# A change to a kernel

A Trainium2 kernel in Tile. Each change is traced through the code before it is run; then its result is given, and at the end why.

## The inputs

From the reference program:

~~~python
D_MODEL = 1024
BATCH = 1
SEQ = 256
DEPTH = 2
DEC_BATCH = 1
DEC_SEQ = 512
PAST_LEN = 128
HEAD_DIM = 64
N_HEADS = D_MODEL // HEAD_DIM
N_HEADS_NA = N_HEADS // 4
N_HEADS_DIL = N_HEADS - N_HEADS_NA
D_NA = N_HEADS_NA * HEAD_DIM
D_DIL = N_HEADS_DIL * HEAD_DIM
GRID_W = 64
NA_ROWS = 8
NA_COLS = 16
NA_Q_COLS = 16
NA_K_COLS = NA_Q_COLS + NA_COLS
DIL_PATTERNS = ((128, 1), (512, 4), (2048, 16))
DIL_BLOCK = 64
N_EXPERTS = 16
EXPERT_FF = D_MODEL
CAPACITY_FACTOR = 2
RMS_EPS = 1e-6
kernel_name = 'hybrid_na_dilated_ec_encoder'
_drawn_inputs = setup_inputs
def setup_inputs(seed: int = 0) -> dict:
    key = jax.random.key(seed)
    ks = jax.random.split(key, 14)
    f32 = jnp.float32
    nrm = jax.random.normal
    return {
        'x_prompt': nrm(ks[0], (BATCH, SEQ, D_MODEL), f32),
        'x_sample': nrm(ks[1], (DEC_BATCH, DEC_SEQ, D_MODEL), f32),
        'norm1': 1.0 + 0.01 * nrm(ks[2], (DEPTH, D_MODEL), f32),
        'w_in': nrm(ks[3], (DEPTH, D_MODEL, 3 * D_MODEL), f32) * D_MODEL ** -0.5,
        'rpb': 0.1 * nrm(ks[4], (DEPTH, N_HEADS_NA, 2 * NA_ROWS - 1, 2 * NA_COLS - 1), f32),
        'gain_na': 1.0 + 0.01 * nrm(ks[5], (DEPTH, D_NA), f32),
        'gain_dil': 1.0 + 0.01 * nrm(ks[6], (DEPTH, D_DIL), f32),
        'w_out': nrm(ks[7], (DEPTH, D_MODEL, D_MODEL), f32) * D_MODEL ** -0.5,
        'norm2': 1.0 + 0.01 * nrm(ks[8], (DEPTH, D_MODEL), f32),
        'w_router': nrm(ks[9], (DEPTH, D_MODEL, N_EXPERTS), f32) * D_MODEL ** -0.5,
        'w_gate': nrm(ks[10], (DEPTH, N_EXPERTS, D_MODEL, EXPERT_FF), f32) * D_MODEL ** -0.5,
        'w_up': nrm(ks[11], (DEPTH, N_EXPERTS, D_MODEL, EXPERT_FF), f32) * D_MODEL ** -0.5,
        'w_down': nrm(ks[12], (DEPTH, N_EXPERTS, EXPERT_FF, D_MODEL), f32) * EXPERT_FF ** -0.5,
        'final_norm': 1.0 + 0.01 * nrm(ks[13], (D_MODEL,), f32),
    }
def setup_inputs(seed=0):
    import zlib
    import numpy as np
    out = dict(_drawn_inputs(seed))
    spreads = {}
    factors = {'norm1': 2.983, 'gain_na': 6.731, 'gain_dil': 5.375, 'norm2': 5.581, 'final_norm': 5.495}
    for name, (base, spread) in spreads.items():
        noise = np.random.default_rng([zlib.crc32(name.encode()), seed]).standard_normal(out[name].shape)
        drawn = base * np.exp(spread * noise) if base else spread * noise
        out[name] = __import__('jax').numpy.asarray(drawn.astype(out[name].dtype))
    for name, factor in factors.items():
        out[name] = (out[name] * factor).astype(out[name].dtype)
    return out
~~~

## The kernel

This version passes the check below. Parts that the changes do not touch are left out, as marked.

~~~python
from contextlib import ExitStack
import numpy as np
import concourse.bass as bass
import concourse.tile as tile
from concourse import mybir
F32 = mybir.dt.float32
F32R = mybir.dt.float32r
U32 = mybir.dt.uint32
AF = mybir.ActivationFunctionType
OP = mybir.AluOpType
AX = mybir.AxisListType
D = 1024
KT = D // 128
DEPTH = 2
HEADS = 16
DH = 64
NA_HEADS = 4
EXPERTS = 16
FF = 1024
EPS = 1e-6
SP, SS = 256, 512
NTOK = SS + SP
# ... lines 23 to 28 stand in the diff
class Stream:
# ... lines 30 to 36 stand in the diff
        first = len(self.raw)
        self.raw += [(g, i) for i in range(parts)]
        return first
    def prefetch(self, n):
        while self.loaded < min(n, len(self.load)):
            pool, src, parts, _ = self.load[self.loaded]
            t = pool.tile([128, parts * 2048], F32, name="raw")
# ... lines 44 to 63 stand in the diff
def drain(*gens):
    for g in gens:
        for _ in g:
            pass
def weave(main, side, share):
    due = 0.0
    for c in main:
        due += c * share
        while due > 0:
            d = next(side, None)
            if d is None:
                due = float("-inf")
            else:
                due -= d
        yield c
    yield from side
class Kernel:
    def __init__(self, ctx, tc, a):
        self.ctx, self.tc, self.nc, self.a = ctx, tc, tc.nc, a
        nc = self.nc
        self.const = ctx.enter_context(tc.tile_pool(name="const", bufs=1))
        self.dram = ctx.enter_context(tc.tile_pool(name="dram", bufs=1, space=bass.MemoryType.DRAM))
        self.hilo = ctx.enter_context(tc.tile_pool(name="hilo", bufs=3))
        ctx.enter_context(tc.manual_schedule())
        self.ident = self.const.tile([128, 128], F32, name="ident")
        nc.scalar.dma_start(self.ident, a["ident"])
        self.half = self.const.tile([128, 16], F32, name="half")
        nc.gpsimd.memset(self.half, -0.5)
        self.gcol = self.const.tile([128, DEPTH, KT], F32, name="gcol")
        nc.gpsimd.dma_start(self.gcol, a["gains"])
        self.wr = self.const.tile([128, DEPTH, KT, EXPERTS], F32, name="wr")
        nc.gpsimd.dma_start(self.wr, a["w_router"])
        self.xres = self.dram.tile([NTOK, D], F32, name="xres")
        self.table = self.dram.tile([NTOK, D], F32, name="table")
        self.ws = Stream(nc, self.hilo)
    def psum(self, tag, shape=(128, 512)):
        return self.pp.tile(list(shape), F32, name=tag, bufs=1 if tag in ("av", "o") else 2)
    def x_rows(self, l, tr, t):
        if l == 0:
            return self.a["x_sample" if tr == 0 else "x_prompt"][t * 128:(t + 1) * 128]
        r = tr * SS + t * 128
        return self.xres[r:r + 128]
    def rstd(self, pool, ss, n, scale):
        nc = self.nc
        v = pool.tile([128, n], F32, name="var")
        nc.vector.tensor_scalar(v, ss, scale, EPS, op0=OP.mult, op1=OP.add)
        r = pool.tile([128, n], F32, name="rstd")
        nc.gpsimd.tensor_tensor(r, v, self.half[:, :n], op=OP.pow)
        return r
    def bcast(self, pool, row, name):
        t = pool.tile([128, D], F32, name=name)
        self.nc.gpsimd.dma_start(t, bass.AP(tensor=row.tensor, offset=row.offset, ap=[[0, 128], [1, D]]))
        return t
    def norm_tile(self, pool, x, g, out):
        nc = self.nc
        ss = pool.tile([128, 1], F32, name="ss")
        nc.scalar.activation(out, x, AF.Square, accum_out=ss)
        r = self.rstd(pool, ss, 1, 1.0 / D)
# ... lines 122 to 128 stand in the diff
            x = pool.tile([128, D], F32, name="x", bufs=2)
            nc.scalar.dma_start(x, self.x_rows(l, tr, t))
            h = pool.tile([128, D], F32, name="xn", bufs=T)
            self.norm_tile(pool, x, g, h)
            xn.append(h)
            yield 0.1
        for k in range(KT):
# ... lines 136 to 142 stand in the diff
    def project(self, first, T, pool, hT, qk, vs):
# ... lines 144 to 150 stand in the diff
                out = [pool.tile([128, S], F32R, name=f"qk{j}", bufs=2) for j in range(4)]
                for a in range(2):
                    p = self.psum("pj")[:, :S]
                    for k in range(KT):
# ... lines 155 to 182 stand in the diff
        for k in range(KT):
# ... lines 184 to 335 stand in the diff
        for t in range(T):
            h = pool.tile([128, D], F32, name="h2", bufs=2)
            self.norm_tile(pool, xo[:, t, :], g, h)
            r = tr * SS + t * 128
            nc.gpsimd.dma_start(self.table[r:r + 128], h)
            yield 0.1
            for b in range(2):
                p = self.psum("tp")
                for k in range(4):
                    nc.tensor.transpose(p[:, k * 128:(k + 1) * 128], h[:, (4 * b + k) * 128:(4 * b + k + 1) * 128],
                                        self.ident)
                dst = hT[:, 4 * b:4 * b + 4, t * 128:(t + 1) * 128]
                src = p.rearrange("p (k c) -> p k c", k=4)
                if b:
                    nc.scalar.activation(dst, src, AF.Copy)
                else:
                    nc.vector.tensor_copy(dst, src)
                yield 0.45
        lg = self.psum("o", (128, T, EXPERTS))
        for t in range(T):
            for k in range(KT):
                nc.tensor.matmul(lg[:, t, :], hT[:, k, t * 128:(t + 1) * 128], self.wr[:, l, k, :],
                                 start=k == 0, stop=k == KT - 1)
            yield 1.7
        mx = pool.tile([128, T], F32, name="rmx")
        nc.vector.tensor_reduce(mx, lg, axis=AX.X, op=OP.max)
        e = pool.tile([128, T, EXPERTS], F32, name="re")
        nc.vector.tensor_tensor(e, lg, mx[:, :, None].to_broadcast([128, T, EXPERTS]), op=OP.subtract)
        nc.scalar.activation(e, e, AF.Exp)
        sm = pool.tile([128, T], F32, name="rsm")
        nc.vector.tensor_reduce(sm, e, axis=AX.X, op=OP.add)
        nc.vector.reciprocal(sm, sm)
        nc.vector.tensor_mul(e, e, sm[:, :, None].to_broadcast([128, T, EXPERTS]))
        yield 1.0
        p = self.psum("tp")
        for t in range(T):
            nc.tensor.transpose(p[:EXPERTS, t * 128:(t + 1) * 128], e[:, t, :], self.ident)
        aff = pool.tile([EXPERTS, S], F32, name="aff")
        nc.vector.tensor_copy(aff, p[:EXPERTS, :S])
        yield 0.5
        gv, iv = route
        c0, n = (0, CAP_S) if tr == 0 else (CAP_S, CAP_P)
        ix = pool.tile([EXPERTS, n], U32, name="ix")
        for i in range(n // 8):
            v = gv[:, c0 + 8 * i:c0 + 8 * i + 8]
            nc.vector.max(v, aff)
            nc.vector.max_index(ix[:, 8 * i:8 * i + 8], v, aff)
            nc.vector.match_replace(aff, v, aff, -1.0)
            yield 0.1
        nc.vector.tensor_scalar(iv[:, c0:c0 + n], ix, float(tr * SS), None, op0=OP.add)
        yield 0.1
    def experts(self, l, first, pool, gT, iT):
        nc = self.nc
        xT, sil, hT = {}, {}, {}
        def gather(e):
            x = pool.tile([CAP, D], F32, name="xe", bufs=2)
            nc.gpsimd.indirect_dma_start(out=x, out_offset=None, in_=self.table,
                                         in_offset=bass.IndirectOffsetOnAxis(ap=iT[:, e:e + 1], axis=0))
            return x
        def flip(x, name):
            hi = pool.tile([128, KT, CAP], F32R, name=name + "h", bufs=2 if name == "x" else 1)
            lo = pool.tile([128, KT, CAP], F32R, name=name + "l", bufs=2 if name == "x" else 1)
            for b in range(2):
                p = self.pp.tile([128, 4, CAP], F32, name="tp", bufs=2)
                for k in range(4):
                    c = (4 * b + k) * 128
                    nc.tensor.transpose(p[:, k, :], x[:, c:c + 128], self.ident[:CAP, :CAP])
                s = slice(4 * b, 4 * b + 4)
                nc.scalar.activation(hi[:, s, :], p, AF.Copy)
                nc.vector.tensor_sub(lo[:, s, :], p, hi[:, s, :].bitcast(F32))
            return hi, lo
        def product(c, x, ps):
            for i in range(4):
                hi, lo = self.ws.get(c + i)
                for kk in range(2):
                    k = 2 * i + kk
                    for w, (y, a) in enumerate(((x[0], hi), (x[0], lo), (x[1], hi))):
                        for b in range(2):
                            o = kk * D + b * 512
                            nc.tensor.matmul(ps[b], y[:, k, :], a[:, o:o + 512], start=k == 0 and w == 0,
                                             stop=k == KT - 1 and w == 2)
                yield i
        def acc(tag):
            return [self.pp.tile([CAP, 512], F32, name=tag + str(b)) for b in range(2)]
        xe = {0: gather(0)}
        xT[0] = flip(xe.pop(0), "x")
        c = first
        ups = None
        for e in range(EXPERTS + 1):
            if e < EXPERTS:
                gp = acc("g")
                if e + 1 < EXPERTS:
                    xe[e + 1] = gather(e + 1)
                for i in product(c, xT[e], gp):
                    if i == 0 and e > 0:
                        hT[e - 1] = flip(hid, "h")
                c += 4
                sl = pool.tile([CAP, FF], F32, name="sil", bufs=1)
                for b in range(2):
                    nc.scalar.activation(sl[:, b * 512:(b + 1) * 512], gp[b], AF.Silu)
            else:
                hT[e - 1] = flip(hid, "h")
            if e > 0:
                dp = acc("d")
                for i in product(c, hT[e - 1], dp):
                    if i == 1 and e + 1 < EXPERTS:
                        xT[e + 1] = flip(xe.pop(e + 1), "x")
                c += 4
                y = pool.tile([CAP, D], F32, name="ye", bufs=2)
                for b in range(2):
                    nc.scalar.activation(y[:, b * 512:(b + 1) * 512], dp[b], AF.Copy, scale=gT[:, e - 1:e])
                nc.gpsimd.indirect_dma_start(
                    out=self.xres, out_offset=bass.IndirectOffsetOnAxis(ap=iT[:, e - 1:e], axis=0),
                    in_=y, in_offset=None, compute_op=OP.add)
            elif EXPERTS > 1:
                xT[1] = flip(xe.pop(1), "x")
            if e < EXPERTS:
                up = acc("u")
                for i in product(c, xT[e], up):
                    pass
                c += 4
                hid = pool.tile([CAP, FF], F32, name="hid", bufs=1)
                for b in range(2):
                    s = slice(b * 512, (b + 1) * 512)
                    nc.vector.tensor_mul(hid[:, s], up[b], sl[:, s])
    def layer(self, l):
        nc, tc, a = self.nc, self.tc, self.a
        with ExitStack() as lay:
            small = lay.enter_context(tc.tile_pool(name="route", bufs=1))
            gv = small.tile([EXPERTS, CAP], F32, name="gv")
            iv = small.tile([EXPERTS, CAP], F32, name="iv")
            gT = small.tile([CAP, EXPERTS], F32, name="gT")
            iT = small.tile([CAP, EXPERTS], U32, name="iT")
# ... lines 469 to 494 stand in the diff
                nc.vector.tensor_copy(gT, p[:CAP, 0:EXPERTS])
                nc.vector.tensor_copy(iT, p[:CAP, EXPERTS:2 * EXPERTS])
            with ExitStack() as ex:
                self.pp = ex.enter_context(tc.tile_pool(name="pe", bufs=1, space=bass.MemoryType.PSUM,
                                                        reuse_waits="tile"))
                raw = ex.enter_context(tc.tile_pool(name="rawe", bufs=3, reuse_waits="tile"))
                act = ex.enter_context(tc.tile_pool(name="act", bufs=1, reuse_waits="tile"))
                order = [("w_gate", 0), ("w_up", 0)]
                for e in range(1, EXPERTS):
                    order += [("w_gate", e), ("w_down", e - 1), ("w_up", e)]
                order.append(("w_down", EXPERTS - 1))
                f = [self.ws.add(raw, a[n][l, e], 4, 2) for n, e in order]
                self.ws.prefetch(len(self.ws.load) - len(order) + 3)
                self.ws.convert(f[0] + 2)
                self.experts(l, f[0], act, gT, iT)
    def final(self):
        nc, tc = self.nc, self.tc
        with tc.tile_pool(name="fin", bufs=2, reuse_waits="tile") as pool:
            g = self.bcast(pool, self.a["final_norm"], "gf")
            for t in range(NTOK // 128):
                x = pool.tile([128, D], F32, name="x", bufs=3)
                nc.sync.dma_start(x, self.xres[t * 128:(t + 1) * 128])
                h = pool.tile([128, D], F32, name="xn", bufs=3)
                self.norm_tile(pool, x, g, h)
                o = self.a["y_sample"][t * 128:(t + 1) * 128] if t < SS // 128 else \
                    self.a["y_prompt"][t * 128 - SS:(t + 1) * 128 - SS]
                nc.scalar.dma_start(o, h)
def build(tc, aps):
    with ExitStack() as ctx:
        k = Kernel(ctx, tc, aps)
        for l in range(DEPTH):
            k.layer(l)
        k.final()
def alibi_slopes(n):
    import math
    def pow2(m):
        start = 2.0 ** (-8.0 / m)
        return [start ** (i + 1) for i in range(m)]
    if math.log2(n).is_integer():
        s = pow2(n)
    else:
        c = 2 ** int(math.floor(math.log2(n)))
        s = pow2(c) + pow2(2 * c)[0::2][:n - c]
    return np.asarray(s, dtype=np.float32)
def dilated_table():
    d = np.abs(np.arange(128)[:, None] - np.arange(TW)[None, :] + (SS - 128))
    c = (d <= 64).astype(np.int32) + ((d % 4 == 0) & (d <= 256)) + ((d % 16 == 0) & (d <= 1024))
    log = np.where(c > 0, np.log(np.maximum(c, 1)), 0.0).astype(np.float32)
    s = alibi_slopes(HEADS - NA_HEADS)
    b = -s[:, None, None] * d.astype(np.float32)[None] + log[None]
    return np.where(c[None] > 0, b, np.float32(BIG)).astype(np.float32)
def na_table(rpb):
    p, j = np.arange(128)[:, None], np.arange(TW)[None, :] - (SS - 128)
    ro = j // 64 - p // 64
    qc, kc = p % 64, j % 64
    w0 = np.clip(qc - 8, 0, 48)
    ok = (kc >= w0) & (kc < w0 + 16)
    t = rpb[:, :, np.clip(ro + 7, 0, 14), np.clip(kc - qc + 15, 0, 30)]
    out = np.full(t.shape, BIG, np.float32)
    out[:, :, ok] = t[:, :, ok]
    return out
def layout(i):
    A = {k: np.asarray(v) for k, v in i.items()}
    w = A["w_in"].reshape(DEPTH, KT, 128, 3 * D)
    units = np.empty((DEPTH, len(UNITS), 128, 2048), np.float32)
    for n, (kind, u) in enumerate(UNITS):
        if kind == "v":
            b = w[:, :, :, 2 * D + 256 * u:2 * D + 256 * (u + 1)].transpose(0, 2, 1, 3)
        else:
            b = np.stack([w[:, :, :, a * D + 128 * u:a * D + 128 * (u + 1)] for a in range(2)], 1)
            b = b.transpose(0, 3, 1, 2, 4)
        units[:, n] = b.reshape(DEPTH, 128, 2048)
    wo = A["w_out"].reshape(DEPTH, KT, 128, 4, 256).transpose(0, 3, 2, 1, 4).reshape(DEPTH, 4, 128, 2048)
    out = {
        "x_sample": A["x_sample"].reshape(SS, D), "x_prompt": A["x_prompt"].reshape(SP, D),
        "w_in": units, "w_out": wo,
        "tab_na": na_table(A["rpb"]), "tab_dil": dilated_table(),
        "ident": np.eye(128, dtype=np.float32),
        "norm1": A["norm1"], "norm2": A["norm2"], "final_norm": A["final_norm"].reshape(1, D),
        "gains": np.concatenate([A["gain_na"], A["gain_dil"]], 1).reshape(DEPTH, KT, 128).transpose(2, 0, 1),
        "w_router": A["w_router"].reshape(DEPTH, KT, 128, EXPERTS).transpose(2, 0, 1, 3),
    }
    for n in ("w_gate", "w_up", "w_down"):
        out[n] = A[n].reshape(DEPTH, EXPERTS, KT, 128, D).transpose(0, 1, 3, 2, 4).reshape(
            DEPTH, EXPERTS, 128, KT * D)
    return {k: np.ascontiguousarray(v) for k, v in out.items()}
def kernel(**inputs):
    import concourse.bacc as bacc
    from concourse.bass_utils import run_bass_kernel_spmd
# ... lines 584 to 586 left out
    for n, v in arrays.items():
        aps[n] = nc.dram_tensor(f"in_{n}", v.shape, mybir.dt.from_np(v.dtype), kind="ExternalInput").ap()
    aps["y_prompt"] = nc.dram_tensor("y_prompt", (SP, D), F32, kind="ExternalOutput").ap()
    aps["y_sample"] = nc.dram_tensor("y_sample", (SS, D), F32, kind="ExternalOutput").ap()
# ... lines 591 to 594 left out
    return y["y_prompt"].reshape(1, SP, D), y["y_sample"].reshape(1, SS, D)
~~~

## The check

Each version is built for the chip and then run in the instruction-level simulator with its race detector on. The run must end, and the outputs must be finite and agree with the reference within bounds. A version can fail by a data race, a semaphore race, a deadlock, NaN or inf, wrong values, a read of memory that it has not written, or a refusal by the build. The simulator fills memory that was never written with NaN and refuses most reads of bytes that still belong to an earlier tile. Tile gives a tile its slot at its first write; tiles of one tag take their slots in the order in which the code first writes them, while other ready work may be reordered; a deadlock over slots is found when the kernel is built. The race detector takes semaphore waits and drains, with what follows from them, as order. Queue order serves between TensorE's matmuls and transposes, except in the row-tile case below; on another engine it does not order a compute instruction's write after an earlier compute instruction's read, whatever the distance. It also counts as data races, when nothing orders them, two engines on one PSUM bank and 32-partition quadrant, reads included; two matmuls from different row tiles of one tiling mode into one bank and quadrant; and two Pool instructions in which different Q7 cores both read or both write the same 16 partitions, the cores being counted from each operand's start partition. A wait on an engine's compute instruction covers its earlier compute instructions. Most reads of SBUF or PSUM bytes last written under another tensor's name are refused, padding included.

## Change 1, to the kernel above

~~~diff
--- before.py
+++ after.py
@@ -23,6 +23,7 @@
 CAP_S, CAP_P = 2 * SS // EXPERTS, 2 * SP // EXPERTS
 CAP = CAP_S + CAP_P
 TW = 2 * SS - 128
+TILES = (SS // 128, SP // 128)
 BIG = -1.0e30
 UNITS = [("v", 0), ("qk", 0), ("qk", 1), ("v", 1), ("qk", 2), ("qk", 3),
          ("v", 2), ("qk", 4), ("qk", 5), ("v", 3), ("qk", 6), ("qk", 7)]
@@ -30,7 +31,7 @@
     def __init__(self, nc, hilo):
         self.nc, self.hilo = nc, hilo
         self.raw, self.parts, self.load = [], {}, []
-        self.loaded = self.split = 0
+        self.loaded = self.split = self.at = 0
     def add(self, pool, src, parts, ahead):
         g = len(self.load)
         self.load.append((pool, src, parts, ahead))
@@ -44,20 +45,28 @@
             self.nc.sync.dma_start(t, src)
             self.load[self.loaded] = (t,) + self.load[self.loaded][1:]
             self.loaded += 1
-    def convert(self, n):
-        nc = self.nc
-        while self.split < min(n, len(self.raw)):
-            g, i = self.raw[self.split]
+    def piece(self, cut):
+        nc = self.nc
+        if self.split >= len(self.raw):
+            return
+        g, i = self.raw[self.split]
+        if self.at == 0:
             self.prefetch(g + 1)
-            w = self.load[g][0][:, i * 2048:(i + 1) * 2048]
-            hi = self.hilo.tile([128, 2048], F32R, name="hi")
-            lo = self.hilo.tile([128, 2048], F32R, name="lo")
-            nc.scalar.activation(hi, w, AF.Copy)
-            nc.vector.tensor_sub(lo, w, hi.bitcast(F32))
-            self.parts[self.split] = (hi, lo)
+            self.parts[self.split] = [self.hilo.tile([128, 2048], F32R, name=n) for n in ("hi", "lo")]
+        n = 2048 // cut
+        hi, lo = (t[:, self.at:self.at + n] for t in self.parts[self.split])
+        w = self.load[g][0][:, i * 2048 + self.at:i * 2048 + self.at + n]
+        nc.scalar.activation(hi, w, AF.Copy)
+        nc.vector.tensor_sub(lo, w, hi.bitcast(F32))
+        self.at += n
+        if self.at == 2048:
+            self.at = 0
             self.split += 1
             if i == self.load[g][2] - 1:
                 self.prefetch(g + 1 + self.load[g][3])
+    def convert(self, n, cut=1):
+        while self.split < min(n, len(self.raw)):
+            self.piece(cut if self.at == 0 else 2048 // (2048 - self.at))
     def get(self, i, ahead=2):
         self.convert(i + 1 + ahead)
         return self.parts.pop(i)
@@ -122,7 +131,8 @@
         nc.vector.scalar_tensor_tensor(out, x, r, g, op0=OP.mult, op1=OP.mult)
     def norm1(self, l, tr, pool, hT):
         nc = self.nc
-        T = (SS if tr == 0 else SP) // 128
+        T = TILES[tr]
+        S = T * 128
         g = self.bcast(pool, self.a["norm1"][l:l + 1], "g1")
         xn = []
         for t in range(T):
@@ -136,7 +146,6 @@
             p = self.psum("tp")
             for t in range(T):
                 nc.tensor.transpose(p[:, t * 128:(t + 1) * 128], xn[t][:, k * 128:(k + 1) * 128], self.ident)
-            S = T * 128
             nc.scalar.activation(hT[0][:, k, :], p[:, :S], AF.Copy)
             nc.vector.tensor_sub(hT[1][:, k, :], p[:, :S], hT[0][:, k, :].bitcast(F32))
             yield 0.11 * T
@@ -144,7 +153,8 @@
         nc = self.nc
         S = T * 128
         for n, (kind, i) in enumerate(UNITS):
-            hi, lo = self.ws.get(first + n)
+            hi, lo = self.ws.get(first + n, 1 if n < len(UNITS) - 1 else 0)
+            self.units = n
             if kind == "qk":
                 hi = hi.rearrange("p (a k c) -> p a k c", a=2, k=KT)
                 lo = lo.rearrange("p (a k c) -> p a k c", a=2, k=KT)
@@ -155,28 +165,36 @@
                         nc.tensor.matmul(p, hi[:, a, k, :], hT[0][:, k, :], start=k == 0, stop=False)
                         nc.tensor.matmul(p, hi[:, a, k, :], hT[1][:, k, :], start=False, stop=False)
                         nc.tensor.matmul(p, lo[:, a, k, :], hT[0][:, k, :], start=False, stop=k == KT - 1)
-                        if k == 3:
-                            yield 0.25
+                        if k == 1:
+                            self.ws.piece(2)
+                        self.units += 1 / 16
+                        if k < KT - 1:
+                            yield 0.16 * T
                     h, r = out[2 * a], out[2 * a + 1]
                     s = DH ** -0.5 if a == 0 else 1.0
                     nc.scalar.activation(h, p, AF.Copy, scale=s)
                     nc.vector.scalar_tensor_tensor(r, p, s, h.bitcast(F32), op0=OP.mult, op1=OP.subtract)
                     if a == 1:
                         qk[i] = out
-                    yield 0.25
+                    yield 0.16 * T
             else:
                 hi = hi.rearrange("p (k c) -> p k c", k=KT)
                 lo = lo.rearrange("p (k c) -> p k c", k=KT)
                 v = pool.tile([128, T, 4, 2, DH], F32R, name="v", bufs=2)
                 for t in range(T):
                     p = self.psum("pj")[:, :256]
-                    self.x_stationary(p, hT, t, hi, lo)
+                    for k in self.x_stationary(p, hT, t, hi, lo):
+                        self.units += 1 / (8 * T)
+                        if k == 3 and t % (T // 2) == 0:
+                            self.ws.piece(2)
+                        if k < KT - 1:
+                            yield 0.32
                     pv = p.rearrange("p (h d) -> p h d", h=4)
                     nc.scalar.activation(v[:, t, :, 0, :], pv, AF.Copy)
                     nc.vector.tensor_sub(v[:, t, :, 1, :], pv, v[:, t, :, 0, :].bitcast(F32))
                     if t == T - 1:
                         vs[i] = v
-                    yield 1.0 / T
+                    yield 0.32
     def x_stationary(self, p, hT, t, hi, lo):
         nc = self.nc
         s = slice(t * 128, (t + 1) * 128)
@@ -184,152 +202,175 @@
             nc.tensor.matmul(p, hT[0][:, k, s], hi[:, k, :], start=k == 0, stop=False)
             nc.tensor.matmul(p, hT[0][:, k, s], lo[:, k, :], start=False, stop=False)
             nc.tensor.matmul(p, hT[1][:, k, s], hi[:, k, :], start=False, stop=k == KT - 1)
-    def scores(self, l, h, T, pool, qk):
-        nc = self.nc
+            yield k
+    def mixer(self, l, tr, pool, hT, oT, first):
+        nc = self.nc
+        T = TILES[tr]
         S = T * 128
-        tab = pool.tile([128, TW], F32, name="tab", bufs=2)
-        nc.gpsimd.dma_start(tab, self.a["tab_na"][l, h] if h < NA_HEADS else self.a["tab_dil"][h - NA_HEADS])
-        qh, ql, kh, kl = qk[h // 2]
-        r = slice((h % 2) * DH, (h % 2 + 1) * DH)
-        den = pool.tile([128, T], F32, name="den", bufs=4)
-        P = []
-        for t in range(T):
-            p = self.psum("s")[:, :S]
-            s = slice(t * 128, (t + 1) * 128)
-            nc.tensor.matmul(p, qh[r, s], kh[r], start=True, stop=False)
-            nc.tensor.matmul(p, qh[r, s], kl[r], start=False, stop=False)
-            nc.tensor.matmul(p, ql[r, s], kh[r], start=False, stop=True)
-            o = SS - 128 - 128 * t
-            m = pool.tile([128, 1], F32, name="m", bufs=4)
-            nc.vector.tensor_tensor_reduce(out=p, in0=p, in1=tab[:, o:o + S], scale=-1.0, scalar=3.0e38,
-                                           op0=OP.add, op1=OP.min, accum_out=m)
-            e = pool.tile([128, S], F32, name="e", bufs=2 * T)
-            nc.scalar.activation(e, p, AF.Exp, bias=m, scale=-1.0, accum_out=den[:, t:t + 1])
-            P.append(e)
-        return P, den
-    def flip(self, P, T, pool):
-        nc = self.nc
-        S = T * 128
-        out = []
-        for j in range(T):
-            p = self.psum("tp")[:, :S]
-            for t in range(T):
-                nc.tensor.transpose(p[:, t * 128:(t + 1) * 128], P[t][:, j * 128:(j + 1) * 128], self.ident)
-            h = pool.tile([128, S], F32R, name="ph", bufs=min(T, 3))
-            r = pool.tile([128, S], F32R, name="pl", bufs=min(T, 3))
-            nc.scalar.activation(h, p, AF.Copy)
-            nc.vector.tensor_sub(r, p, h.bitcast(F32))
-            out.append((h, r))
-            yield out
-    def mixer(self, l, tr, pool, hT, oT, first):
-        nc = self.nc
-        T = (SS if tr == 0 else SP) // 128
-        S = T * 128
+        G = 512 // S
         qk, vs = {}, {}
         pj = self.project(first, T, pool, hT, qk, vs)
-        cost = 11.0 * T / 4
-        state = {"done": 0.0, "due": 2.0}
-        def fill():
-            while state["done"] < min(state["due"], len(UNITS)) - 1e-6:
-                c = next(pj)
-                state["done"] += c
-                yield c * cost
-        st, uT, on = {}, {}, {}
-        for h in range(HEADS + 4):
-            if h < HEADS:
-                state["due"] = max(state["due"], UNITS.index(("qk", h // 2)) + 1)
-                yield from fill()
-                st[h] = self.scores(l, h, T, pool, qk)
-                yield 0.65 * T
-            state["due"] += 0.28
-            yield from fill()
-            j = h - 1
-            if 0 <= j < HEADS:
-                state["due"] = max(state["due"], UNITS.index(("v", j // 4)) + 1)
-                yield from fill()
-                P, den = st[j]
-                v = vs[j // 4]
-                av = self.psum("av")[:, :S]
-                gen = self.flip(P, T, pool)
-                pend = next(gen)
-                for c in range(T):
-                    if c + 1 < T:
-                        next(gen)
-                    elif True:
-                        state["due"] += 0.25
-                        yield from fill()
-                    ph, pl = pend[c]
-                    w = v[:, c, j % 4, :, :].rearrange("p a d -> p (a d)")
-                    nc.tensor.matmul(av, w, ph, start=c == 0, stop=False)
-                    nc.tensor.matmul(av, w, pl, start=False, stop=c == T - 1)
-                if j % 2 == 0:
-                    uT[j // 2] = pool.tile([128, S], F32, name="uT", bufs=2)
-                t = pool.tile([64, S], F32, name="ut", bufs=1)
-                nc.scalar.activation(t, av[64:128], AF.Copy)
-                nc.vector.tensor_add(uT[j // 2][(j % 2) * DH:(j % 2 + 1) * DH], av[0:64], t)
-                yield 0.9 * T
-            state["due"] += 0.28
-            yield from fill()
-            j = h - 2
-            if j >= 1 and j % 2 == 1 and j < HEADS:
-                i = j // 2
-                p = self.psum("o")[:, :S]
+        self.units = 0
+        groups = HEADS // G
+        tabs, den, e, flip, av, uT, on = {}, {}, {}, {}, {}, {}, {}
+        def need(kind, i):
+            u = UNITS.index((kind, i))
+            while (i not in qk) if kind == "qk" else (i not in vs):
+                yield next(pj)
+        def table(g):
+            if g >= groups:
+                return
+            for h in range(g * G, g * G + G):
+                tabs[h] = pool.tile([128, TW], F32, name="tab", bufs=2 * G)
+                nc.gpsimd.dma_start(tabs[h], self.a["tab_na"][l, h] if h < NA_HEADS
+                                    else self.a["tab_dil"][h - NA_HEADS])
+        def scores(g, t):
+            if t == 0:
+                den[g] = pool.tile([128, T, G], F32, name="den", bufs=4)
+            p = self.psum("s").rearrange("p (g s) -> p g s", g=G)
+            x = pool.tile([128, G, S], F32, name="e", bufs=2 * T)
+            e[g, t] = x
+            s = slice(t * 128, (t + 1) * 128)
+            for j in range(G):
+                h = g * G + j
+                qh, ql, kh, kl = qk[h // 2]
+                r = slice((h % 2) * DH, (h % 2 + 1) * DH)
+                nc.tensor.matmul(p[:, j], qh[r, s], kh[r], start=True, stop=False)
+                nc.tensor.matmul(p[:, j], qh[r, s], kl[r], start=False, stop=False)
+                nc.tensor.matmul(p[:, j], ql[r, s], kh[r], start=False, stop=True)
+            o = SS - 128 - 128 * t
+            for j in range(G):
+                m = pool.tile([128, 1], F32, name="m", bufs=8)
+                nc.vector.tensor_tensor_reduce(out=p[:, j], in0=p[:, j], in1=tabs[g * G + j][:, o:o + S],
+                                               scale=-1.0, scalar=3.0e38, op0=OP.add, op1=OP.min, accum_out=m)
+                nc.scalar.activation(x[:, j], p[:, j], AF.Exp, bias=m, scale=-1.0,
+                                     accum_out=den[g][:, t, j:j + 1])
+        def turn(g, j):
+            p = self.psum("tp")
+            for a in range(G):
                 for t in range(T):
-                    nc.tensor.transpose(p[:, t * 128:(t + 1) * 128], uT[i][:, t * 128:(t + 1) * 128], self.ident)
-                sq = pool.tile([128, S], F32, name="sq", bufs=1)
-                nc.scalar.activation(sq, p, AF.Square)
-                ss = pool.tile([128, T, 2], F32, name="oss")
-                nc.vector.tensor_reduce(ss.rearrange("p t a -> p (t a)"), sq.rearrange("p (g d) -> p g d", d=DH),
-                                        axis=AX.X, op=OP.add)
-                d2 = pool.tile([128, T, 2], F32, name="od2")
+                    nc.tensor.transpose(p[:, a * S + t * 128:a * S + (t + 1) * 128],
+                                        e[g, t][:, a, j * 128:(j + 1) * 128], self.ident)
+            hi = pool.tile([128, G, S], F32R, name="ph", bufs=3)
+            lo = pool.tile([128, G, S], F32R, name="pl", bufs=3)
+            nc.scalar.activation(hi.rearrange("p g s -> p (g s)"), p, AF.Copy)
+            nc.vector.tensor_sub(lo.rearrange("p g s -> p (g s)"), p, hi.rearrange("p g s -> p (g s)").bitcast(F32))
+            flip[g, j] = hi, lo
+        def values(g, j):
+            if j == 0:
+                av[g] = self.psum("av").rearrange("p (g s) -> p g s", g=G)
+            hi, lo = flip.pop((g, j))
+            for a in range(G):
+                h = g * G + a
+                w = vs[h // 4][:, j, h % 4, :, :].rearrange("p a d -> p (a d)")
+                nc.tensor.matmul(av[g][:, a], w, hi[:, a], start=j == 0, stop=False, skip_group_check=True)
+                nc.tensor.matmul(av[g][:, a], w, lo[:, a], start=False, stop=j == T - 1, skip_group_check=True)
+            if j == T - 1:
+                ut = pool.tile([64, G, S], F32, name="ut", bufs=1)
+                nc.scalar.activation(ut, av[g][64:128], AF.Copy)
+                for a in range(G):
+                    h = g * G + a
+                    if h % 2 == 0:
+                        uT[h // 2] = pool.tile([128, S], F32, name="uT", bufs=2)
+                    nc.vector.tensor_add(uT[h // 2][(h % 2) * DH:(h % 2 + 1) * DH], av[g][0:64, a], ut[:, a])
+        def norm(i):
+            p = self.psum("o")[:, :S]
+            for t in range(T):
+                nc.tensor.transpose(p[:, t * 128:(t + 1) * 128], uT[i][:, t * 128:(t + 1) * 128], self.ident)
+            sq = pool.tile([128, S], F32, name="sq", bufs=1)
+            nc.scalar.activation(sq, p, AF.Square)
+            ss = pool.tile([128, 2 * T], F32, name="oss")
+            nc.vector.tensor_reduce(ss, sq.rearrange("p (g d) -> p g d", d=DH), axis=AX.X, op=OP.add)
+            d2 = pool.tile([128, T, 2], F32, name="od2")
+            if G == 2:
+                nc.vector.scalar_tensor_tensor(d2, den[i], EPS, den[i], op0=OP.mult, op1=OP.mult)
+            else:
                 for a in range(2):
-                    dn = st[2 * i + a][1]
+                    dn = den[2 * i + a][:, :, 0]
                     nc.vector.scalar_tensor_tensor(d2[:, :, a], dn, EPS, dn, op0=OP.mult, op1=OP.mult)
-                va = pool.tile([128, T, 2], F32, name="ova")
-                nc.vector.scalar_tensor_tensor(va, ss, 1.0 / DH, d2, op0=OP.mult, op1=OP.add)
-                r = pool.tile([128, T, 2], F32, name="or")
-                nc.gpsimd.tensor_tensor(r.rearrange("p t a -> p (t a)"), va.rearrange("p t a -> p (t a)"),
-                                        self.half[:, :2 * T], op=OP.pow)
-                o = pool.tile([128, S], F32, name="on", bufs=1)
-                nc.vector.tensor_mul(o.rearrange("p (g d) -> p g d", d=DH), p.rearrange("p (g d) -> p g d", d=DH),
-                                     r.rearrange("p t a -> p (t a)")[:, :, None].to_broadcast([128, 2 * T, DH]))
-                on[i] = o
-                yield 0.11 * T
-            j = h - 3
-            if j >= 1 and j % 2 == 1 and j < HEADS:
-                i = j // 2
-                p = self.psum("o")[:, :S]
-                o = on.pop(i)
-                for t in range(T):
-                    nc.tensor.transpose(p[:, t * 128:(t + 1) * 128], o[:, t * 128:(t + 1) * 128], self.ident)
-                nc.scalar.activation(oT[:, i, :], p, AF.Copy, scale=self.gcol[:, l, i:i + 1])
-                yield 0.11 * T
-        drain(pj)
-    def out_proj(self, l, tr, pool, oT, oS, first, xo):
-        nc = self.nc
-        T = (SS if tr == 0 else SP) // 128
-        for k in range(KT):
-            nc.scalar.activation(oS[0][:, k, :], oT[:, k, :], AF.Copy)
-            nc.vector.tensor_sub(oS[1][:, k, :], oT[:, k, :], oS[0][:, k, :].bitcast(F32))
+            d2 = d2.rearrange("p t a -> p (t a)")
+            va = pool.tile([128, 2 * T], F32, name="ova")
+            nc.vector.scalar_tensor_tensor(va, ss, 1.0 / DH, d2, op0=OP.mult, op1=OP.add)
+            r = pool.tile([128, 2 * T], F32, name="or")
+            nc.gpsimd.tensor_tensor(r, va, self.half[:, :2 * T], op=OP.pow)
+            on[i] = pool.tile([128, S], F32, name="on", bufs=1)
+            nc.vector.tensor_mul(on[i].rearrange("p (g d) -> p g d", d=DH), p.rearrange("p (g d) -> p g d", d=DH),
+                                 r[:, :, None].to_broadcast([128, 2 * T, DH]))
+        def back(i):
+            p = self.psum("o")[:, :S]
+            o = on.pop(i)
+            for t in range(T):
+                nc.tensor.transpose(p[:, t * 128:(t + 1) * 128], o[:, t * 128:(t + 1) * 128], self.ident)
+            nc.scalar.activation(oT[:, i, :], p, AF.Copy, scale=self.gcol[:, l, i:i + 1])
+        def fill(x):
+            while self.units < min(2.35 + 0.75 * x, len(UNITS) - 0.01):
+                c = next(pj, None)
+                if c is None:
+                    break
+                yield c
+        table(0)
+        for g in range(groups + 3):
+            x = g * G
+            atoms = []
+            if g < groups:
+                yield from need("qk", x // 2)
+                table(g + 1)
+                S_ = [(lambda t=t: scores(g, t), 0.64) for t in range(T)]
+            else:
+                S_ = [None] * T
+            f = g - 1
+            if 0 <= f < groups:
+                yield from need("v", f * G // 4)
+                X_ = [(lambda j=j: turn(f, j), 0.43) for j in range(T)]
+                A_ = [(lambda j=j: values(f, j), 0.43) for j in range(T)]
+            else:
+                X_ = A_ = [None] * T
+            N_ = []
+            if G == 2:
+                if 0 <= g - 2 < groups:
+                    N_ = [(lambda: norm(g - 2), 0.22)]
+                B_ = [(lambda: back(g - 3), 0.22)] if 0 <= g - 3 < groups else []
+            else:
+                N_ = [(lambda: norm((g - 2) // 2), 0.43)] if g % 2 == 1 and 0 <= g - 2 < groups else []
+                B_ = [(lambda: back((g - 3) // 2), 0.43)] if g % 2 == 0 and 0 <= g - 3 < groups else []
+            if T == 4:
+                atoms = [S_[0], X_[0], *N_, S_[1], X_[1], A_[0], S_[2], X_[2], A_[1], S_[3], X_[3], A_[2],
+                         *B_, A_[3]]
+            else:
+                atoms = [S_[0], X_[0], *N_, S_[1], X_[1], A_[0], *B_, A_[1]]
+            atoms = [a for a in atoms if a]
+            for n, (fn, c) in enumerate(atoms):
+                fn()
+                yield c
+                yield from fill(x + G * (n + 1) / len(atoms))
+        yield from pj
+    def out_proj(self, l, tr, oT, oS, first, xo):
+        nc = self.nc
+        T = TILES[tr]
         for t in range(T):
             nc.scalar.dma_start(xo[:, t, :], self.x_rows(l, tr, t))
-        yield 0.1
+        for t in range(T):
+            s = slice(t * 128, (t + 1) * 128)
+            nc.scalar.activation(oS[0][:, :, s], oT[:, :, s], AF.Copy)
+            nc.vector.tensor_sub(oS[1][:, :, s], oT[:, :, s], oS[0][:, :, s].bitcast(F32))
         for n in range(4):
             hi, lo = self.ws.get(first + n, min(2, 3 - n))
             hi = hi.rearrange("p (k c) -> p k c", k=KT)
             lo = lo.rearrange("p (k c) -> p k c", k=KT)
             for t in range(T):
                 p = self.psum("pj")[:, :256]
-                self.x_stationary(p, oS, t, hi, lo)
+                for k in self.x_stationary(p, oS, t, hi, lo):
+                    if k < KT - 1:
+                        yield 0.32
                 s = xo[:, t, n * 256:(n + 1) * 256]
                 nc.vector.tensor_add(s, s, p)
                 if n == 3:
                     r = tr * SS + t * 128
                     nc.gpsimd.dma_start(self.xres[r:r + 128], xo[:, t, :])
-                yield 2.6
+                yield 0.32
     def router(self, l, tr, pool, xo, route):
         nc = self.nc
-        T = (SS if tr == 0 else SP) // 128
+        T = TILES[tr]
         S = T * 128
         g = self.bcast(pool, self.a["norm2"][l:l + 1], "g2")
         hT = pool.tile([128, KT, S], F32, name="h2T")
@@ -469,26 +510,42 @@
             with ExitStack() as mx:
                 self.pp = mx.enter_context(tc.tile_pool(name="ps", bufs=2, space=bass.MemoryType.PSUM,
                                                         reuse_waits="tile"))
-                for tr in range(2):
-                    T = (SS if tr == 0 else SP) // 128
-                    S = T * 128
-                    with ExitStack() as st:
-                        big = st.enter_context(tc.tile_pool(name="big", bufs=1, reuse_waits="tile"))
-                        raw = st.enter_context(tc.tile_pool(name="rawm", bufs=2, reuse_waits="tile"))
-                        fu = [self.ws.add(raw, a["w_in"][l, i], 1, 1) for i in range(len(UNITS))]
-                        fo = [self.ws.add(raw, a["w_out"][l, i], 1, 1) for i in range(4)]
-                        self.ws.prefetch(len(self.ws.load) - 14)
-                        hT = [big.tile([128, KT, S], F32R, name=f"hT{i}") for i in range(2)]
-                        with tc.tile_pool(name="nrm", bufs=1, reuse_waits="tile") as np_:
-                            drain(self.norm1(l, tr, np_, hT))
-                        oT = big.tile([128, KT, S], F32, name="oT")
-                        with tc.tile_pool(name="att", bufs=2, reuse_waits="tile") as att:
-                            drain(self.mixer(l, tr, att, hT, oT, fu[0]))
-                        oS = [big.tile([128, KT, S], F32R, name=f"hT{i}") for i in range(2)]
-                        with tc.tile_pool(name="rt", bufs=1, reuse_waits="tile") as rt:
-                            xo = rt.tile([128, T, D], F32, name="xo")
-                            drain(self.out_proj(l, tr, rt, oT, oS, fo[0], xo))
-                            drain(self.router(l, tr, rt, xo, (gv, iv)))
+                raw = mx.enter_context(tc.tile_pool(name="rawm", bufs=2, reuse_waits="tile"))
+                add = lambda n, k: [self.ws.add(raw, a[n][l, i], 1, 1) for i in range(k)][0]
+                f = [(add("w_in", len(UNITS)), add("w_out", 4)) for _ in range(2)]
+                self.ws.prefetch(len(self.ws.load) - 30)
+                def pool(name, st, bufs=1, side="left"):
+                    return st.enter_context(tc.tile_pool(name=name, bufs=bufs, reuse_waits="tile", side=side))
+                def split_pair(p, S, name):
+                    return [p.tile([128, KT, S], F32R, name=f"{name}{i}") for i in range(2)]
+                st0, st1, str_ = (mx.enter_context(ExitStack()) for _ in range(3))
+                big0 = pool("big0", st0)
+                hT = split_pair(big0, SS, "hT")
+                with ExitStack() as s:
+                    drain(self.norm1(l, 0, pool("nrm0", s), hT))
+                oT = big0.tile([128, KT, SS], F32, name="oT")
+                with ExitStack() as s:
+                    drain(self.mixer(l, 0, pool("att0", s, 2), hT, oT, f[0][0]))
+                oS = split_pair(big0, SS, "hT")
+                big1 = pool("big1", st1, side="right")
+                hT1 = split_pair(big1, SP, "hT")
+                rt0 = pool("rt0", str_, side="right")
+                xo = rt0.tile([128, TILES[0], D], F32, name="xo")
+                with ExitStack() as s:
+                    side = self.norm1(l, 1, pool("nrm1", s), hT1)
+                    drain(weave(self.out_proj(l, 0, oT, oS, f[0][1], xo), side, 0.15))
+                st0.close()
+                oT1 = big1.tile([128, KT, SP], F32, name="oT")
+                with ExitStack() as s:
+                    side = self.router(l, 0, rt0, xo, (gv, iv))
+                    drain(weave(self.mixer(l, 1, pool("att1", s, 2), hT1, oT1, f[1][0]), side, 0.35))
+                str_.close()
+                oS1 = split_pair(big1, SP, "hT")
+                with ExitStack() as s:
+                    rt1 = pool("rt1", s)
+                    xo = rt1.tile([128, TILES[1], D], F32, name="xo")
+                    drain(self.out_proj(l, 1, oT1, oS1, f[1][1], xo))
+                    drain(self.router(l, 1, rt1, xo, (gv, iv)))
                 p = self.psum("tp")
                 nc.tensor.transpose(p[:CAP, 0:EXPERTS], gv, self.ident[:EXPERTS, :EXPERTS])
                 nc.tensor.transpose(p[:CAP, EXPERTS:2 * EXPERTS], iv, self.ident[:EXPERTS, :EXPERTS])
~~~

### Trace

1. Hunks in order.
- `TILES` is added.
- `Stream`: `convert` is split into `piece(cut)` with cursor `at`; tags `hi`/`lo` of `hilo` (bufs 3).
- `norm1`: `S` is moved up.
- `project`: `get(..., 1 or 0)`, `self.units`, two `piece(2)` per unit, more yields; tags `qk0..3`, `v`, PSUM `pj`.
- `x_stationary` becomes a generator.
- `mixer` is rewritten in groups of `G = 512 // S` heads. PSUM `s`, `tp`, `av`, `o`; SBUF `tab`, `den`, `e`, `m`, `ph`, `pl`, `ut`, `uT`, `sq`, `oss`, `od2`, `ova`, `or`, `on`.
- `out_proj`: splits by token tile, and yields.
- `layer`: one `rawm` pool for both streams, left/right pools, `weave` of norm1 with out_proj and of router with mixer.

2. `Stream`. Can `hilo` run over three slots? At unit n, `get(first+n, 1)` has converted n and n+1; the two `piece(2)` calls write both halves of n+2. That is three tiles, and the slot taken is that of n-1, whose matmuls were issued already. For `v`, `t % (T // 2) == 0` gives t=0,2 for T=4 and t=0,1 for T=2, two halves again. At n=11 the pieces convert w_out unit 13, then `get(12, 2)` adds 14. A half-done unit would be closed by `2048 // (2048 - self.at)` = 2. All 2048 columns are written before a reader. `prefetch(len - 30)` loads 2 of 32 into `rawm`'s two slots. Closed.

3. `qk` slots, T=4 (G=1). Unit u first writes its tiles once the limit exceeds u+0.4375. qk3 (unit 5) needs qk1 free, last read in `scores(3, 3)` at atom index 9 of 13. The fill before it has limit 2.35+0.75*(3+9/13) = 5.12, below 5.44. For qk7 at g=11: 11.12 against 11.44. The `v` tile of unit 6 writes above 6.219; the last read of v0 follows a limit of 2.35+0.75*(4+12/13) = 6.04. These hold.

4. `v` slots, T=2 (G=2). v2 (unit 6) first writes above 6.4375. At g=2 the atoms are S0,X0,N,S1,X1,A0,A1; after A0 the limit is 2.35+0.75*(4+12/7) = 6.64. So the ScalarE write of v2 is coded before `values(1, 1)`, the last reader of v0. Is this a cycle? That PE work needs `flip[1, 1]`, produced by ScalarE at X1, earlier in its queue, and `av[1]`, already held. The main work so far costs about 40, times 0.35 = 14, so the router (about 13.2) is spent and adds no PE work in between. TensorE can reach A1 without the blocked write. Whether the builder's manual schedule takes such a forward wait is not printed; no cycle of queues by itself.

5. `e`, `ph`, `den`, `uT`. T=4: X0,X1,A0,X2,A1,X3,A2,A3 keeps at most three `ph` alive. `e` has 2T slots, and `e[g+2,0]` comes after all turns of g. `den[g]` with four slots is read by `norm` no more than three groups later. `uT` with G=2: `uT[i]` is written at step i+1 and read by `norm(i)` at step i+2; two slots suffice. Nothing stuck here.

6. `on` and PSUM `o`, T=4. Slots: `bufs=1` for `name="on"`, and `psum` gives `1 if tag in ("av", "o")`. `norm(i)` runs at odd g=2i+3, `back(i)` at even g=2i+4, `norm(i+1)` at 2i+5. Each `on` is consumed before the next is written. Closed by the parity tests on `g % 2`.

7. The same, T=2 (G=2). `N_ = [(lambda: norm(g - 2), 0.22)]` and `B_ = [(lambda: back(g - 3), 0.22)]` both stand in one step, and the order is `[S_[0], X_[0], *N_, S_[1], X_[1], A_[0], *B_, A_[1]]`: norm before back. By hand:
- g=2: `norm(0)` takes PSUM `o` tile p0, writes on[0] into the single `on` slot from p0; p0 is then released.
- g=3: `norm(1)` transposes uT[1] into a new `o` tile p1, in the only slot. Its last read of p1 is `nc.vector.tensor_mul(on[i]...)`, which is also the first write of on[1].
- on[1] needs the slot of on[0], still to be read by `back(0)`.
- `back(0)`, later in g=3, begins with `p = self.psum("o")` and transposes `o = on.pop(i)` into it. Its first write needs p1's slot, held until that `tensor_mul` has read p1.

8. Can anything break this ring? The `tensor_mul` waits for on[0]'s release, which only `back(0)`'s transposes give. Those transposes are what must wait for p1's release, which only the `tensor_mul` gives. Reordering other ready work cannot help: both tags have a single slot, and tiles of tag `o` are first written in code order, p1 before `back`'s. `reuse_waits="tile"` concerns how reuse is waited for; it adds no slot. Queue order does not even enter, so this differs from step 4. The ring is closed for every schedule, and it appears in layer 0, prompt stream.

9. Does anything refuse earlier? SBUF, sample mixer: `hilo` 48 KiB, `rawm` 16, `big0` 48, att0 about 77, total about 190 KiB. While out_proj is woven with norm1: 48+16+48+16+46+20, about 194. Both are under the roughly 208 KiB that the Trainium skill gives as usable. PSUM tags: 2+2+2+1+1 = 8 banks. `rt0` stands on `big1` on the right and closes first; `nrm1` closes before `big0`. No refusal shows.

10. Remaining places. `av` with G=2: two groups in one bank at disjoint columns, interleaved; head 1's start clears head 0's bits after both of head 0's j=0 matmuls. By the Trainium skill's account of `first_mm`, the whole 2 KiB bank × quadrant loses its bits, so head 0's j=1 matmul would overwrite its j=0 sum. `skip_group_check=True` silences the check. That points to wrong values for the prompt stream, but only in a run that gets built.

11. Weighing. The ring of `on` and `o` in step 7 is certain on every schedule and is met while the slots are assigned at build. The overwritten sum of step 10 would come only at run time, and step 4 is uncertain. The forecast is a deadlock over slots, found at the build.

Verdict before the run: it deadlocks (chance of passing: 3 in 100).

### Result

The version deadlocked.

~~~text
DeadlockException: Deadlock detected!
Tile raw_4295 (needed by I-4296, InstDMACopy from kernel.py::45) is waiting for a slot of tag 'raw' (without tag= or offset=, a tile's tag is its name) of pool 'rawm' (bufs=2); all of that tag's slots are held by raw_4057, raw_4174.
Tile tab_4250 (needed by I-4251, InstDMACopy from kernel.py::225) is waiting for a slot of tag 'tab' (without tag= or offset=, a tile's tag is its name) of pool 'att1' (bufs=4); all of that tag's slots are held by tab_3858, tab_3860, tab_4065, tab_4067.
Tile on_4135 (needed by I-4136, InstTensorTensor from kernel.py::297) is waiting for a slot of tag 'on' (without tag= or offset=, a tile's tag is its name) of pool 'att1' (bufs=1); all of that tag's slots are held by on_3934.
Tile o_4210 (needed by I-4211, InstMatmult from kernel.py::303) is waiting for a slot of tag 'o' (without tag= or offset=, a tile's tag is its name) of pool 'ps' (bufs=1); all of that tag's slots are held by o_4122.
If the tiles on a line above must be live at the same time, raise bufs= for their tag or give some of them another tag.
  line 648, in kernel: with tile.TileContext(nc) as tc:
~~~

## Trying a fix

Step 7 found this ring: `on_4135` is `norm(1)`'s, waiting for `on_3934`, and `o_4210` is `back(0)`'s, waiting for `o_4122`. The repair must put `back` before `norm`. Step 10's overwritten `av` sum needs one clear per bank, by head `a == 0` only.

~~~diff
--- before.py
+++ after.py
@@ -264,5 +264,6 @@
                 h = g * G + a
                 w = vs[h // 4][:, j, h % 4, :, :].rearrange("p a d -> p (a d)")
-                nc.tensor.matmul(av[g][:, a], w, hi[:, a], start=j == 0, stop=False, skip_group_check=True)
+                nc.tensor.matmul(av[g][:, a], w, hi[:, a], start=j == 0 and a == 0, stop=False,
+                                 skip_group_check=True)
                 nc.tensor.matmul(av[g][:, a], w, lo[:, a], start=False, stop=j == T - 1, skip_group_check=True)
             if j == T - 1:
@@ -338,5 +339,5 @@
                          *B_, A_[3]]
             else:
-                atoms = [S_[0], X_[0], *N_, S_[1], X_[1], A_[0], *B_, A_[1]]
+                atoms = [S_[0], X_[0], *B_, S_[1], X_[1], A_[0], *N_, A_[1]]
             atoms = [a for a in atoms if a]
             for n, (fn, c) in enumerate(atoms):
~~~

`back(g - 3)` now reads the old `on` before `norm(g - 2)` takes either single slot, and `norm` still precedes the next `uT` write. Head 1 overwrites on cleared bits and both `av` sums survive. No space is added. At g=4 the v3 write precedes `values(3, 1)`, but TensorE needs nothing behind it. The router's `o` tile is finished before `norm(0)`. A later slot ring or an unseen race remains the risk. Chance of passing: 80 in 100.

The patched version failed with a data race.

~~~text
PsumBankConflict: PSUM bank conflict (core 0): PE WRITE(s_3501) and the earlier PE WRITE(s_3501) both use PSUM bank 4, partitions 0-31, and nothing orders them: the earlier instruction is PE instruction #1971 and engine PE is only synchronized with PE instructions through #1964. PSUM collision: two Tensor Engine matmuls from different row tiles (stationary operands at SBUF partitions 0 and 64, tiling mode 64x128) write the same PSUM bank quadrant (partitions 0-127 and 0-127) without ordering. The PE array runs different row tiles of one tiling mode concurrently; on trn2 this is NRT error 1004 (PSUM_COLLISION) at 4 or more fp32 columns per matmul and silently wrong sums at 1-2 columns. Order the two with a semaphore wait, or put them on different banks. (neuron-cc's scheduler fences such pairs, in a pass concourse does not run; Tile serializes the accesses to each PSUM bank.)
[cut]
~~~

### A second try, on top of the first

The slot ring is gone: the version builds, and a data race that it hid now shows. Both writers are PE on `s_3501`, bank 4, with stationary operands at SBUF partitions 0 and 64. In `scores` with `G = 2`, `r` is rows 0 to 63 for head 2g and 64 to 127 for head 2g+1, while `p[:, 0]` and `p[:, 1]` lie in one 2 KiB bank. The even head's last matmul and the odd head's first follow each other with no wait, and queue order does not serve across row tiles. The change's shared tile `p = self.psum("s").rearrange(...)` set it off; before, each head had its own tile. A repair must give each head its own bank. The two slots of `s` supply that. `av` and `tp` contract all 128 rows, so they may stay shared.

~~~diff
--- before.py
+++ after.py
@@ -228,5 +228,5 @@
             if t == 0:
                 den[g] = pool.tile([128, T, G], F32, name="den", bufs=4)
-            p = self.psum("s").rearrange("p (g s) -> p g s", g=G)
+            p = [self.psum("s")[:, :S] for _ in range(G)]
             x = pool.tile([128, G, S], F32, name="e", bufs=2 * T)
             e[g, t] = x
@@ -236,13 +236,13 @@
                 qh, ql, kh, kl = qk[h // 2]
                 r = slice((h % 2) * DH, (h % 2 + 1) * DH)
-                nc.tensor.matmul(p[:, j], qh[r, s], kh[r], start=True, stop=False)
-                nc.tensor.matmul(p[:, j], qh[r, s], kl[r], start=False, stop=False)
-                nc.tensor.matmul(p[:, j], ql[r, s], kh[r], start=False, stop=True)
+                nc.tensor.matmul(p[j], qh[r, s], kh[r], start=True, stop=False)
+                nc.tensor.matmul(p[j], qh[r, s], kl[r], start=False, stop=False)
+                nc.tensor.matmul(p[j], ql[r, s], kh[r], start=False, stop=True)
             o = SS - 128 - 128 * t
             for j in range(G):
                 m = pool.tile([128, 1], F32, name="m", bufs=8)
-                nc.vector.tensor_tensor_reduce(out=p[:, j], in0=p[:, j], in1=tabs[g * G + j][:, o:o + S],
+                nc.vector.tensor_tensor_reduce(out=p[j], in0=p[j], in1=tabs[g * G + j][:, o:o + S],
                                                scale=-1.0, scalar=3.0e38, op0=OP.add, op1=OP.min, accum_out=m)
-                nc.scalar.activation(x[:, j], p[:, j], AF.Exp, bias=m, scale=-1.0,
+                nc.scalar.activation(x[:, j], p[j], AF.Exp, bias=m, scale=-1.0,
                                      accum_out=den[g][:, t, j:j + 1])
         def turn(g, j):
~~~

The heads of a pair now write different banks, and a slot's next tile waits for the DVE and ScalarE accesses of its last. PSUM stays at 2+2+2+1+1 = 8 banks. Each `scores` call with `G = 2` takes both `s` slots, so the next one needs the previous exponentials, which are coded earlier and wait for nothing later. A new slot ring is unlikely; a further fault behind the race weighs more. Chance of passing: 84 in 100.

The patched version passed the check.

The patch cures the ring, the row-tile race and, by step 10, the `av` sum, for the check; it was not run on a chip. No run tested the `start` hunk alone. In the prompt stream both `s` slots go to one `scores` call, so each head's tile in the next call waits for the accesses of the tile that held its slot. The first try's "must put" is too strong: by the code, `bufs=2` for `on` also breaks the ring, though no run tried it. So is the second's "must give": its message also offers a semaphore wait.

## Why change 1 failed

The rule comes from the message and the slot counts in the code: a tile waits at its first write until its slot's holder is released. Before the change the same two blocks had the same slots, but norm ran at odd `j = h - 2` and back at odd `j = h - 3`, hence on alternate h.

The race has its own rule, given by the second message: matmuls from different row tiles of one tiling mode must not write one bank and quadrant without ordering between them. Until the change each `scores` call handled one head, and the reads of a slot's last tile stood between two heads in one bank.

For `av` the rule is the Trainium skill's on `first_mm`: of groups open at once in one bank and quadrant, only the first matmul issued there may clear, and the groups use disjoint columns. A memset to zero with no clear on any matmul is its other way. One head per `av` tile kept that rule before.

On a chip. The build stops while the instructions are being ordered, so no program exists and nothing reaches a chip.

The trace in hindsight. Steps 7 and 8 decided it. Step 5's count for `uT` agrees with the code, and the first message lists no `uT` tile.

Step 4's doubt over the `v` tile is answered: the patched version still codes that ScalarE write before `values(1, 1)`, and it builds. Step 9's second sum takes `big1` at 16 KiB, without the 8 KiB of `oT1`, while it counts `rt0` in full. With `oT1` it is about 202 KiB, still under the limit, and the later versions build.

Step 10 looked at two heads sharing a bank, but for `av`; it did not put the same question to `s`, where the heads also start at different partitions. Its own fault was mended in the first try and so never ran unmended. The pass is consistent with step 10's reading, but does not show it alone.

To carry over. When a rewrite regroups pipeline stages into one step, check for each tag whose slots can all be taken, single-slot tags first, whether the producer of the next tile is issued before the consumer of the tile that holds its slot, and whether that consumer in turn needs what only the producer releases. Do so for every shape the loop takes (here `T` = 2 as well as `T` = 4). Where it also puts two heads into one PSUM bank, check their row tiles and their `start` flags.
